# A change to a kernel

A Trainium2 kernel in raw Bass. Each change is traced through the code before it is run; then its result is given, and at the end why.

## The inputs

From the reference program:

~~~python
D_MODEL = 1024
BATCH = 1
SEQ = 512
DEPTH = 2
GRID_W = 64
CTX_LEN = 256
EPS = 1e-6
ROPE_BASE = 10000.0
CHUNK = 64
GLA_HEADS = 4
GLA_DK = D_MODEL // 16
GLA_DV = D_MODEL // 8
GLA_RANK = 16
GLA_TAU = 16.0
MLSTM_HEADS = 4
MLSTM_DH = D_MODEL // 8
MIX_WIDTH = GLA_HEADS * GLA_DV + MLSTM_HEADS * MLSTM_DH
EVEN_SIZES = (GLA_HEADS * GLA_DK, GLA_HEADS * GLA_DK, GLA_HEADS * GLA_DV, GLA_HEADS * GLA_DV, 2 * GLA_RANK,
              MLSTM_HEADS * MLSTM_DH, MLSTM_HEADS * MLSTM_DH, MLSTM_HEADS * MLSTM_DH, MLSTM_HEADS * MLSTM_DH,
              4 * MLSTM_HEADS)
EVEN_IN = sum(EVEN_SIZES)
NA_HEADS = 16
NA_DH = D_MODEL // NA_HEADS
NA_WIN_H = 8
NA_WIN_W = 16
D_FF = ((8 * D_MODEL // 3 + 255) // 256) * 256
FFN_CONV = 3
kernel_name = 'hybrid_gla_mlstm_natten_convffn_dit'
_drawn_inputs = setup_inputs
def setup_inputs(seed: int = 0) -> dict:
    key = jax.random.key(seed)
    ks = jax.random.split(key, 24)
    n_even = (DEPTH + 1) // 2
    n_odd = DEPTH // 2
    D = D_MODEL
    nrm = lambda k, shape, s: jax.random.normal(k, shape, jnp.float32) * s
    in_gate_b = nrm(ks[12], (n_even, 2, 1, MLSTM_HEADS), 0.1)
    fg_gate_b = jnp.linspace(3.0, 6.0, MLSTM_HEADS, dtype=jnp.float32)[None, None, None, :] + nrm(ks[13], (n_even, 2, 1, MLSTM_HEADS), 0.1)
    return {
        'x': nrm(ks[0], (BATCH, SEQ, D), 1.0),
        'c': nrm(ks[1], (BATCH, D), 1.0),
        'ctx': nrm(ks[2], (BATCH, CTX_LEN, D), 1.0),
        'c_ctx': nrm(ks[3], (D,), 1.0),
        'mod_w': nrm(ks[4], (DEPTH, D, 6 * D), 0.5 * D ** -0.5),
        'mod_b': nrm(ks[5], (DEPTH, 6 * D), 0.02),
        'norm_mix_w': 1.0 + nrm(ks[6], (DEPTH, D), 0.02),
        'norm_ffn_w': 1.0 + nrm(ks[7], (DEPTH, D), 0.02),
        'ev_w_in': nrm(ks[8], (n_even, D, EVEN_IN), D ** -0.5),
        'ev_w_out': nrm(ks[9], (n_even, MIX_WIDTH, D), MIX_WIDTH ** -0.5),
        'gla_a_up': nrm(ks[10], (n_even, 2, GLA_RANK, GLA_HEADS * GLA_DK), GLA_RANK ** -0.5),
        'gla_a_bias': nrm(ks[11], (n_even, 2, GLA_HEADS * GLA_DK), 0.1),
        'gla_norm_w': 1.0 + nrm(ks[14], (n_even, GLA_DV), 0.02),
        'ml_gate_bias': jnp.concatenate([in_gate_b, fg_gate_b], axis=2),
        'ml_norm_w': 1.0 + nrm(ks[15], (n_even, MLSTM_DH), 0.02),
        'na_w_qkv': nrm(ks[16], (n_odd, D, 3 * D), D ** -0.5),
        'na_w_out': nrm(ks[17], (n_odd, D, D), D ** -0.5),
        'na_rpb': nrm(ks[18], (n_odd, NA_HEADS, 2 * NA_WIN_H - 1, 2 * NA_WIN_W - 1), 0.05),
        'ffn_w_up': nrm(ks[19], (DEPTH, D, 2 * D_FF), D ** -0.5),
        'ffn_conv_w': nrm(ks[20], (DEPTH, FFN_CONV, D_FF), FFN_CONV ** -0.5),
        'ffn_conv_b': nrm(ks[21], (DEPTH, D_FF), 0.02),
        'ffn_w_down': nrm(ks[22], (DEPTH, D_FF, D), D_FF ** -0.5),
        'final_norm_w': 1.0 + nrm(ks[23], (D,), 0.02),
    }
def setup_inputs(seed=0):
    import zlib
    import numpy as np
    out = dict(_drawn_inputs(seed))
    spreads = {}
    factors = {'norm_mix_w': 6.264,
     'norm_ffn_w': 6.066,
     'gla_a_bias': 8.0,
     'gla_norm_w': 8.0,
     'ml_norm_w': 63.519,
     'na_rpb': 64.0,
     'ffn_conv_b': 8.0,
     'final_norm_w': 8.293}
    for name, (base, spread) in spreads.items():
        noise = np.random.default_rng([zlib.crc32(name.encode()), seed]).standard_normal(out[name].shape)
        drawn = base * np.exp(spread * noise) if base else spread * noise
        out[name] = __import__('jax').numpy.asarray(drawn.astype(out[name].dtype))
    for name, factor in factors.items():
        out[name] = (out[name] * factor).astype(out[name].dtype)
    return out
~~~

## The kernel

This version passes the check below. Parts that the changes do not touch are left out, as marked.

~~~python
from contextlib import ExitStack, contextmanager
import numpy as np
import concourse.bass as bass
from concourse import mybir
ALU = mybir.AluOpType
ACT = mybir.ActivationFunctionType
AX_X = mybir.AxisListType.X
F32 = mybir.dt.float32
F32R = mybir.dt.float32r
P = 128
D = 1024
KT = D // P
N_CTX, N_LAT = 256, 512
N_TOK = N_CTX + N_LAT
CTX, LAT = slice(0, N_CTX), slice(N_CTX, N_TOK)
TILES = N_TOK // P
# ... lines 17 to 19 left out
GLA_DK, ML_DH = 64, 128
HEADS = 4
# ... lines 22 to 29 left out
FT = D_FF // P
M_GROUP = 4
BLOCK = 1024
RAW_SLOTS, SPLIT_SLOTS = 4, 2
N_IN, N_V, N_OUT, N_UP, N_DOWN, N_QK = 21, 8, 8, 2 * FT, FT, 16
N_FIRST = 5
# ... lines 36 to 53 left out
MOD_TILES = 2 * MOD_PARTS * KT
MOD_FIRST = 2 * KT
S_MIX = MOD_TILES - MOD_FIRST
S_NO_CTX = 8 * KT - MOD_FIRST
assert S_MIX % 4 == 0 and S_UP0 + 40 < S_MIX < S_DOWN0
NEG = -1e30
V_NMIX, V_NFFN, V_NFIN = 0, 16, 32
V_MODB = 40
V_GLAN, V_MLN = V_MODB + MOD_TILES, V_MODB + MOD_TILES + 1
V_ABIAS = V_MLN + 1
V_CONV = V_ABIAS + 4
V_GATEB = V_CONV + 2 * FT * 4
V_CCOL = V_GATEB + 2
V_N = V_CCOL + 2 * KT
def raw_index(s):
    return 2 * s if s < S_MIX else S_MIX + s
# ... lines 70 to 91 left out
        self.sem, self.base, self.k, self.per, self.i = sem, 0, 0, 0, 0
# ... lines 93 to 96 left out
        self.whole, self.base = whole, base
    def at(self, n):
        return self.whole.sem, self.base + n
# ... lines 100 to 102 left out
    def one(self, signal):
        signal.k += 1
        self.newest = signal
        return signal.sem, 1
    def last(self):
        return self.newest.sem, self.newest.count()
# ... lines 109 to 119 left out
def build(nc, xT, start_d, vecs, consts_d, rope_d, reset_d, a_up_d, na_bias_d, c_rows, weights, rows_d, outT):
    ctx = ExitStack()
    with ctx:
        SB0 = 16512
        T = N_TOK * 4
        place = [SB0]
        def at(name, shape, off, dt=F32):
            assert off % 32 == 0
            return nc.alloc_sbuf_tensor_at(name, shape, dt, offset=off)
# ... lines 129 to 142 left out
        ident = take("ident", [P, P])
        ones = take("ones", [P, P])
        vec = take("vec", [P, V_N])
        modm = take("modm", [P, MOD_TILES, 2])
        amod = take("amod", [P, 4, KT, 2])
        epsc = take("epsc", [P, 1])
        rt = take("rt", [P, TILES])
        sc_one = take("sc_one", [P, KT])
# ... lines 151 to 153 left out
        ar = place[0]
        AR_END = 229344
        def norm_buffers(name, off):
            return (at(name + "_sq", [P, 2, N_TOK], off), at(name + "_nt", [P, 2, N_TOK], off + 2 * T),
                    at(name + "_acc", [P, N_TOK], off + 4 * T))
        first_norm = norm_buffers("first_norm", ar)
        later_norm = norm_buffers("later_norm", ar + FT * T)
        fout = at("fout", [P, KT, N_LAT], ar + 5 * T)
        shrow = at("shrow", [P, D], ar + 5 * T)
        start_w = at("start_w", [P, 2, KT, BLOCK], ar + 5 * T + 4096)
        mqk = at("mqk", [P, 8, N_TOK], ar)
        cum = at("cum", [P, 4, N_TOK], ar)
        rW = at("rW", [64, N_TOK], ar + 3 * T)
        rA = at("rA", [64, N_TOK], ar + 4 * T)
        rB = at("rB", [64, N_TOK], ar + 5 * T)
        rP = at("rP", [64, N_TOK], ar + 6 * T)
        rI = at("rI", [64, N_TOK], ar + 7 * T)
        gt = at("gt", [P, TILES, HEADS, P], ar + 8 * T)
        small = at("small", [P, N_TOK], ar + 8 * T)
        logs = [at(f"logs{i}", [P, N_TOK], ar + x * T) for i, x in enumerate((9, 6, 7))]
        reset = at("reset", [P, 2, N_TOK + 1], ar + 10 * T)
        x0 = ar + 12 * T + 32
# ... lines 176 to 205 left out
        sq = at("sq", [P, HEADS, P], cr + 14336)
# ... lines 207 to 229 left out
        ps = ctx.enter_context(nc.psum_tensor("ps", [P, 8, 512], F32))
        def sem(name):
            return Signal(ctx.enter_context(nc.semaphore(name)))
        vec_loaded, const_loaded, ident_loaded, out_stored, c_loaded = map(
            sem, ("vec_loaded", "const_loaded", "ident_loaded", "out_stored", "c_loaded"))
# ... lines 235 to 244 stand in the diff
        act_own, dve_own, pool_own = map(sem, ("act_own", "dve_own", "pool_own"))
        ones_ready, c_ready, pre_ready = map(sem, ("ones_ready", "c_ready", "pre_ready"))
        norm_root, norm_rt, norm_spread = map(sem, ("norm_root", "norm_rt", "norm_spread"))
        DIRECT = (KT - 1, KT - 1, 4, KT - 1, 4)
        acc_added, sq_ready_n, sq_summed, t_ready, u_hi, u_lo = map(sem, (
            "acc_added", "norm_sq_ready", "norm_sq_summed", "t_ready", "u_hi", "u_lo"))
        class Norm:
            def __init__(self, n, direct):
                self.cx_bank = 7 if n == 3 else 5
                self.sq, self.nt, self.acc = later_norm if n else first_norm
                self.direct = direct
# ... lines 256 to 262 left out
        norm = [Norm(n, direct) for n, direct in enumerate(DIRECT)]
        (in_act_took, in_dve_took, cx_took, xs_used, apre_done, apre_taken, apre_log, cum_ready, v_done, v_act, v_dve,
         rows_done, rows_taken, row_ln, row_args, row_exp, rows_stored, cols_turned, cols_taken,
         dec_exp, dec_ready, state_zero) = map(sem, (
# ... lines 267 to 269 left out
        ga_done, gsc_ready, gkt_done, gktok_ready, gkv_done, gS_ready, gT_ready, gi_done, go_taken = map(sem, (
            "ga_done", "gsc_ready", "gkt_done", "gktok_ready", "gkv_done", "gS_ready", "gT_ready", "gi_done", "go_taken"))
        mC_zero, ml_sc, ml_turned, lw_ready, mD_ready, mqs_ready, msc_ready, mks_ready = map(sem, (
            "mC_zero", "ml_sc", "ml_turned", "lw_ready", "mD_ready", "mqs_ready", "msc_ready", "mks_ready"))
        mC_ready, mh_done, mh_taken = map(sem, ("mC_ready", "mh_done", "mh_taken"))
        rP_loaded = [sem(f"rP_loaded{i}") for i in range(2)]
        rI_loaded = [sem(f"rI_loaded{i}") for i in range(2)]
        sq_ready, sq_added, rms_root, rms_ready, g_scaled, m_scaled = map(sem, (
            "sq_ready", "sq_added", "rms_root", "rms_ready", "g_scaled", "m_scaled"))
        g_turned, g_gated, m_turned, m_gated, u_half, g_hi, g_lo, m_hi, m_lo = map(sem, (
# ... lines 280 to 323 left out
        def tile(i):
            return slice(P * i, P * i + P)
        def halves(t):
            return ((CTX, 1), (LAT, 0))
        def blocks(eng_loop, per, count, body, first=4, last=0):
# ... lines 329 to 351 left out
        def hid_at(k, i, toks, step=8):
            if isinstance(i, int):
                return hid[:, k + step * i, toks]
            return hid[:, bass.ds(i * step + k, 1), toks].rearrange("p a n -> p (a n)")
        def cx_bank(n):
            return ps[:, 2 if n % 2 == 0 else 7, 0:N_CTX]
        def lat_of(layer, g, mm):
            bank = 3 + mm if g == 0 else (0, 1, 3, 4)[mm] if layer == 0 else (0, 1, 2, 7)[mm]
            return ps[:, bank, :]
        def ctx_of(mm):
            return ps[:, (2, 7)[mm // 2], 256 * (mm % 2):256 * (mm % 2) + 256]
        block = ctx.enter_context(nc.Block())
# ... lines 364 to 369 stand in the diff
                    sp.wait_ge(used.sem, least + 4 * i)
                src = weights[r] if isinstance(i, int) else \
                    weights[bass.ds(i * turn + r, 1), :, :].rearrange("a p n -> (a p) n")
                sp.dma_start(raw[:, r % 4, :], src).then_inc(raw_loaded[r % 4].sem, 16)
            def run(a, b, used, least):
                turns = (b - a) // 4
                if turns > 1:
                    with sp.Fori(0, turns) as i:
                        for n in range(4):
                            load(a + n, i, used, least + n)
                    a, least = a + 4 * turns, least + 4 * turns
                for n in range(b - a):
                    load(a + n, 0, used, least + n)
            def load_scale(k):
# ... lines 384 to 409 stand in the diff
            sp.dma_start(reset[:, :, :], reset_d).then_inc(const_loaded.sem, 16)
# ... lines 411 to 426 stand in the diff
                sp.dma_start(outT[:, k, :], fout[:, k, :]).then_inc(out_stored.sem, 16)
            sp.wait_ge(out_stored.sem, 16 * KT)
        @block.gpsimd
        def _(pool):
            own = Own(pool)
            pool.memset(ones[:, :], 1.0).then_inc(*own.one(ones_ready))
            pool.memset(epsc[:, :], EPS).then_inc(*own.one(ones_ready))
            def low(s, i):
                pool.wait_ge(*own.last())
                pool.wait_ge(hi_ready.sem, s_count(s, i))
                pool.tensor_tensor(wsp[:, s % 2, 1, :], raw[:, raw_index(s) % 4, :],
# ... lines 438 to 445 stand in the diff
            pool.wait_ge(xs_used.sem, 12)
            pool.wait_ge(*own.last())
            pool.memset(mC[:, :, :, :], 0.0).then_inc(*own.one(mC_zero))
            def weigh(un):
                (n, z, i), b = UNITS[un], un % 2
# ... lines 451 to 453 left out
                pool.tensor_tensor(mD[:, b, :, :], mD[:, b, :, :],
                                   cmask[:, 2 + z, :].unsqueeze(1).to_broadcast([P, HEADS, P]), ALU.add)\
# ... lines 456 to 481 left out
        def _(act):
            own = Own(act)
            def high(s, i=0):
# ... lines 485 to 492 left out
                act.activation(wsp[:, s % 2, 0, :], raw[:, raw_s % 4, :], ACT.Copy).then_inc(*own.one(hi_ready))
            act.wait_ge(vec_loaded.sem, 16)
            act.activation(vec[:, V_CCOL:V_CCOL + 2 * KT], vec[:, V_CCOL:V_CCOL + 2 * KT], ACT.Silu)\
# ... lines 496 to 498 left out
            def square(q, k, toks, updated):
                act.wait_ge(*own.last())
                act.wait_ge(*updated)
                if 3 <= k and k - 2 < q.direct:
                    act.wait_ge(*q.acc_added.at(k - 2))
                elif k >= 3:
# ... lines 505 to 525 stand in the diff
                for k in range(KT):
                    act.wait_ge(*q.t_ready.at(k + 1))
                    act.wait_ge(*own.last())
                    if toks != LAT:
                        act.activation(u[:, k, 0, CTX], q.nt[:, k % 2, CTX], ACT.Identity, bias=B(k, 1))\
                           .then_inc(*own.one(act_own))
                    dst, src = u[:, k, 0, LAT], q.nt[:, k % 2, LAT]
                    if permute:
                        act.activation(src, src, ACT.Identity, bias=B(k, 0)).then_inc(*own.one(act_own))
                        act.wait_ge(*own.last())
                        act.activation(dst.rearrange("p (g r c) -> p r g c", g=8, c=8),
                                       src.rearrange("p (r g c) -> p r g c", g=8, c=8), ACT.Copy)\
                           .then_inc(*own.one(q.hi_ready.whole))
                    else:
                        act.activation(dst, src, ACT.Identity, bias=B(k, 0)).then_inc(*own.one(q.hi_ready.whole))
            def out_projection(s0, q, f, toks):
                for m in range(N_OUT):
                    act.wait_ge(block_used.sem, s0 + m + 1)
                    high(s0 + m + 2)
                    if m:
                        square(q, m - 1, toks, (f.out_updated.sem, m))
                square(q, KT - 1, toks, (f.out_updated.sem, KT))
            def shift(layer, part):
                return lambda k, r: modm[:, (layer * MOD_PARTS + part) * KT + k, r:r + 1]
# ... lines 550 to 561 stand in the diff
            def log_sigmoid_parts(parts, rows, out_signal):
                act.wait_ge(*own.last())
                for src, to in parts:
                    act.activation(to[0:rows, :], src, ACT.Abs).then_inc(*own.one(act_own))
                act.wait_ge(*own.last())
                for src, to in parts:
                    act.activation(to[0:rows, :], to[0:rows, :], ACT.Exp, scale=-1.0).then_inc(*own.one(act_own))
                act.wait_ge(*own.last())
                for src, to in parts:
                    act.activation(to[0:rows, :], to[0:rows, :], ACT.Ln, bias=1.0).then_inc(*own.one(out_signal))
            def decay_taken(zp):
                b = 3 + 2 * (zp % 2)
                act.wait_ge(apre_done.sem, zp + 1)
                for t, bank, w in ((LAT, b, N_LAT), (CTX, b + 1, N_CTX)):
                    act.wait_ge(*own.last())
                    act.activation(cum[:, zp, t], ps[:, bank, 0:w], ACT.Identity,
                                   bias=vec[:, V_ABIAS + zp:V_ABIAS + zp + 1]).then_inc(*own.one(apre_taken))
# ... lines 579 to 582 left out
            def rows_evict():
                act.wait_ge(rows_done.sem, 2)
                for row, b, col in ((rA, 3, 0), (rB, 5, 1)):
                    for t, bank, w in ((LAT, b, N_LAT), (CTX, b + 1, N_CTX)):
                        act.wait_ge(*own.last())
                        act.activation(row[:, t], ps[0:64, bank, 0:w], ACT.Identity,
                                       bias=vec[0:64, V_GATEB + col:V_GATEB + col + 1]).then_inc(*own.one(rows_taken))
            def decay_exps(zp):
                act.wait_ge(cum_ready.sem, zp + 1)
                act.wait_ge(*own.last())
                act.activation(qd[:, zp, :], cum[:, zp, :], ACT.Exp, scale=1.0 / GLA_TAU).then_inc(*own.one(act_own))
                act.activation(kd[:, zp, :], cum[:, zp, :], ACT.Exp, scale=-1.0 / GLA_TAU).then_inc(*own.one(act_own))
# ... lines 595 to 600 left out
            def row_exps():
# ... lines 602 to 605 left out
                act.activation(rB[:, :], rB[:, :], ACT.Exp, scale=-1.0).then_inc(*own.one(row_exp))
# ... lines 607 to 652 left out
            for b in range(N_V):
# ... lines 654 to 668 left out
                for i in range(0, TILES, 2):
                    act.wait_ge(v_done.sem, TILES * cg + i + 1)
                    act.wait_ge(*own.last())
                    out, src = (dst[:, i, :], ps[:, i, :]) if cg == 0 else \
# ... lines 673 to 676 left out
            def states_decayed(s, c):
# ... lines 678 to 681 left out
                for z in range(2):
                    for p in range(GLA_PAIRS):
                        act.activation(gS[:, z, c, p, :], gT[:, z, p, :], ACT.Copy,
                                       scale=gdec[:, 2 * z + p, before(s, z, c):before(s, z, c) + 1])\
# ... lines 686 to 716 left out
            def squared(which, i):
                src = (gt, ml_t)[which]
# ... lines 719 to 730 left out
            def scaled(which, i, turn):
# ... lines 732 to 734 left out
                for hd in range(HEADS):
                    act.activation(dst[:, i, hd, :], dst[:, i, hd, :], ACT.Copy,
                                   scale=rms[:, stat(which, i), hd:hd + 1])\
# ... lines 738 to 794 left out
            def feed_forward(q, layer, s_up, s_down, toks):
                lo, w = (0, CW) if layer == 0 else (L0C, N_LAT)
                cv = V_CONV + layer * FT * 4
                def up(n, i):
                    j, par = n // 2, (n // 2) % 2
                    if n % 2 == 0:
# ... lines 801 to 815 left out
                        act.activation(conv[:, par, lo:lo + w], apad[:, par, lo + 1:lo + 1 + w], ACT.Identity,
                                       bias=c(3), scale=c(1)).then_inc(*own.one(q.c_ready))
# ... lines 818 to 898 left out
            for p in range(N_NA + 4):
# ... lines 900 to 916 left out
                if p >= 7 and p % 4 == 3:
                    m = (p - 7) // 4
                    act.wait_ge(o_done.sem, 2 * m + 2)
                    for n, (out, hi, lo) in enumerate(tokens_of(m)):
                        act.activation(hi, out, ACT.Copy).then_inc(*own.one(y_hi if n else act_own))
# ... lines 922 to 926 left out
        def _(dve):
            own = Own(dve)
            def modulate(m, i, cols=2):
# ... lines 930 to 934 left out
                for col in range(cols - 1, -1, -1):
                    out = modm[:, m, col:col + 1] if isinstance(i, int) else \
                        modm[:, bass.ds(i * 4 + m, 1), col:col + 1].rearrange("p a b -> p (a b)")
                    dve.scalar_tensor_tensor(out=raw[:, r % 4, :] if col == 0 else left[:, :], in0=raw[:, r % 4, :],
                                             scalar=1.0, in1=c[:, col, :], op0=ALU.mult, op1=ALU.mult,
                                             accum_out=out).then_inc(*own.one(mod_done if col == 0 else pre_ready))
            def take_mod(a, b):
                dve.wait_ge(*own.last())
                bias = vec[:, V_MODB + a:V_MODB + b].unsqueeze(2).to_broadcast([P, b - a, 2])
                dve.tensor_tensor(modm[:, a:b, :], modm[:, a:b, :], bias, ALU.add).then_inc(*own.one(dve_own))
            def norm_scale(idx):
# ... lines 946 to 948 left out
                w = vec[:, w0:w0 + KT].unsqueeze(2).to_broadcast([P, KT, 2])
                dve.wait_ge(*own.last())
                dve.scalar_tensor_tensor(out=amod[:, idx, :, :], in0=modm[:, sc:sc + KT, :], scalar=1.0, in1=w,
                                         op0=ALU.add, op1=ALU.mult).then_inc(*own.one(dve_own))
            def add_squares(q, k, toks):
                dve.wait_ge(*q.sq_ready.at(k + 1))
                dve.wait_ge(*own.last())
                dve.tensor_tensor(q.acc[:, toks], q.acc[:, toks], q.sq[:, k % 2, toks], ALU.add)\
                   .then_inc(*own.one(q.acc_added.whole))
            def normalise(q, idx, B, toks, permute=False):
                first = toks.start // P
# ... lines 960 to 966 stand in the diff
                    for k in range(KT):
                        dve.wait_ge(*own.last())
                        dve.scalar_tensor_tensor(out=fout[:, k, :], in0=h[:, k, LAT],
                                                 scalar=vec[:, V_NFIN + k:V_NFIN + k + 1], in1=spread[0],
                                                 op0=ALU.mult, op1=ALU.mult).then_inc(*own.one(q.t_ready.whole))
                    return
                for k in range(KT + 1):
                    if k < KT:
                        dve.wait_ge(*own.last())
                        for t, r in parts:
                            dve.scalar_tensor_tensor(out=q.nt[:, k % 2, t], in0=h[:, k, t],
                                                     scalar=amod[:, idx, k, r:r + 1], in1=spread[r],
                                                     op0=ALU.mult, op1=ALU.mult)\
                               .then_inc(*own.one(q.t_ready.whole if r == 0 else dve_own))
                    if k >= 1:
                        e = k - 1
                        dve.wait_ge(*q.hi_ready.at(e + 1))
                        dve.wait_ge(*own.last())
                        for t, r in parts:
                            src, hi, dst = q.nt[:, e % 2, t], u[:, e, 0, t].bitcast(F32), u[:, e, 1, t]
                            if permute and r == 0:
                                grid = lambda x: x.rearrange("p (g r c) -> p r g c", g=8, c=8)
                                dve.tensor_tensor(grid(dst), src.rearrange("p (r g c) -> p r g c", g=8, c=8),
                                                  grid(hi), ALU.subtract).then_inc(*own.one(q.lo_ready.whole))
                            else:
                                dve.scalar_tensor_tensor(out=dst, in0=src, scalar=B(e, r), in1=hi, op0=ALU.add,
                                                         op1=ALU.subtract)\
                                   .then_inc(*own.one(q.lo_ready.whole if r == 0 else dve_own))
            def shift(layer, part):
                return lambda k, r: modm[:, (layer * MOD_PARTS + part) * KT + k, r:r + 1]
            def scale_of(k):
                dve.wait_ge(sc_loaded[k].sem, 16)
                dve.wait_ge(*own.last())
                for col in (1, 0):
                    dve.scalar_tensor_tensor(out=start_w[:, 0, k, :] if col == 0 else left[:, :],
                                             in0=start_w[:, 0, k, :], scalar=1.0, in1=c_both[:, col, :],
                                             op0=ALU.mult, op1=ALU.mult, accum_out=modm[:, KT + k, col:col + 1])\
                       .then_inc(*own.one(mod_done if col == 0 else pre_ready))
                dve.wait_ge(*own.last())
                dve.scalar_tensor_tensor(out=amod[:, 0, k, :], in0=modm[:, KT + k, :], scalar=sc_one[:, k:k + 1],
# ... lines 1007 to 1030 stand in the diff
                        dve.wait_ge(*own.last())
                        for t, r in ((CTX, 1), (LAT, 0)):
                            dve.scalar_tensor_tensor(out=u[:, e, 1, t], in0=q.nt[:, e % 2, t], scalar=B(e, r),
                                                     in1=u[:, e, 0, t].bitcast(F32), op0=ALU.add, op1=ALU.subtract)\
                               .then_inc(*own.one(q.lo_ready.whole if r == 0 else dve_own))
            dve.memset(modm[:, :, :], 0.0).then_inc(*own.one(dve_own))
            dve.wait_ge(vec_loaded.sem, 16)
            dve.tensor_scalar(sc_one[:, :], vec[:, V_MODB + KT:V_MODB + 2 * KT], 1.0, None, ALU.add)\
               .then_inc(*own.one(dve_own))
# ... lines 1040 to 1049 left out
            def running_sum(zp):
# ... lines 1051 to 1053 left out
                dve.scalar_tensor_tensor(out=log[:, :], in0=cum[:, zp, :], scalar=0.0, in1=log[:, :],
                                         op0=ALU.min, op1=ALU.subtract).then_inc(*own.one(dve_own))
# ... lines 1056 to 1059 left out
                else:
                    dve.tensor_tensor_scan(cum[:, zp, ::-1], reset[:, 0, N_TOK:0:-1], log[:, ::-1], 0.0,
                                           ALU.mult, ALU.add).then_inc(*own.one(cum_ready))
            def turned(n):
# ... lines 1064 to 1068 left out
                dve.scalar_tensor_tensor(out=dst, in0=ps[:, n % 2, :], scalar=q_scale(n), in1=rope[:, cos, :],
                                         op0=ALU.mult, op1=ALU.mult).then_inc(*own.one(in_dve_took))
                dve.wait_ge(*own.last())
                dve.scalar_tensor_tensor(out=xs[:, :], in0=xs[:, :], scalar=q_scale(n), in1=rope[:, sin, :],
                                         op0=ALU.mult, op1=ALU.mult).then_inc(*own.one(dve_own))
# ... lines 1074 to 1146 left out
            for b in range(N_V):
# ... lines 1148 to 1165 left out
                for i in range(1, TILES, 2):
                    dve.wait_ge(v_done.sem, TILES * cg + i + 1)
                    dve.wait_ge(*own.last())
                    out, src = (dst[:, i, :], ps[:, i, :]) if cg == 0 else \
# ... lines 1170 to 1225 left out
            def numerators(un):
# ... lines 1227 to 1242 left out
                for hd in range(HEADS):
                    dst, src, w = ml_t[:, i, hd, :], out(hd, 0, ML_DH), mden[:, hd // 2, hd % 2:hd % 2 + 1]
# ... lines 1245 to 1454 left out
            dve.memset(nab[:, :, :, 0:N_CTX], 0.0).then_inc(*own.one(nab_zero))
# ... lines 1456 to 1460 left out
            for p in range(N_NA + 4):
                if p < N_NA:
                    j = p % NA_TILES
                    dve.wait_ge(bias_loaded[j].sem, 16 * (p // NA_TILES + 1))
                    for e in range(2 * p, 2 * p + 2):
# ... lines 1466 to 1469 left out
                        dve.tensor_tensor_reduce(out=nas[:, x, :], in0=ps[:, 2 * (p % 2) + par, :], in1=nab[:, j, par, :],
                                                 scale=-1.0, scalar=-NEG, op0=ALU.add, op1=ALU.min,
                                                 accum_out=nast[:, x, 0:1]).then_inc(*own.one(s_biased))
                if 1 <= p <= N_NA:
                    x = 2 * (p - 1) % NA_SLOTS
                    dve.wait_ge(p_exp.sem, 2 * p)
                    dve.reciprocal(nast[:, x:x + 2, 2], nast[:, x:x + 2, 1]).then_inc(*own.one(dve_own))
# ... lines 1477 to 1480 left out
                if p >= 7 and p % 4 == 3:
                    m = (p - 7) // 4
                    dve.wait_ge(y_hi.sem, m + 1)
                    for n, (out, hi, lo) in enumerate(tokens_of(m)):
                        dve.tensor_tensor(lo, out, hi.bitcast(F32), ALU.subtract).then_inc(*own.one(y_lo if n else dve_own))
            add_out(ffn[1], S_OUT1, 1, LAT)
            normalise(norm[3], 3, shift(1, 3), LAT)
            feed_forward(ffn[1], 1, S_UP1, S_DOWN1, LAT)
            normalise(norm[4], None, None, LAT)
# ... lines 1490 to 1496 stand in the diff
                    pe.wait_ge(*q.sq_ready.at(k + 1))
                    if k == q.direct - 1:
                        src = q.acc
                        if k:
                            pe.wait_ge(*q.acc_added.at(k))
                    else:
                        src = q.sq[:, k % 2, :]
                    for i in range(first, TILES):
                        mm = pe.matmul(ps[:, q.cx_bank, 2 * i:2 * i + 2], src[:, tile(i)], ones[:, 0:2],
# ... lines 1506 to 1516 stand in the diff
                for k in range(KT):
                    if ready is not None:
                        pe.wait_ge(*ready.at(k + 1))
                    for a, (wp, xp) in enumerate(PASSES):
                        w = wsp[:, s % 2, wp, tile(k)]
                        first, last = k == 0 and a == 0, k == KT - 1 and a == 2
                        if cx is not None:
                            pe.matmul(cx, w, x[:, k, xp, CTX], start=first, stop=last)
                        mm = pe.matmul(lat, w, x[:, k, xp, toks], start=first, stop=last)
                mm.then_inc(*own.one(block_used))
            def tokens(s, b, taken, done):
# ... lines 1528 to 1536 left out
                                           start=(k == 0 and a == 0), stop=(k == KT - 1 and a == 2),
                                           skip_group_check=True)
                        if k == KT - 1:
                            mm.then_inc(*own.one(done))
                if b < 3:
                    mm.then_inc(*own.one(block_used))
# ... lines 1543 to 1558 stand in the diff
                for o in range(2):
                    mm = pe.matmul(ps[0:2, 3 + o, :], vec[:, V_CCOL + 2 * k:V_CCOL + 2 * k + 2],
# ... lines 1561 to 1577 stand in the diff
                if k == 0:
                    pe.wait_ge(lo_ready.sem, s + 1)
                    if n >= 2:
                        pe.wait_ge(in_act_took.sem, n - 1)
                    if 3 <= n <= 14:
                        pe.wait_ge(in_dve_took.sem, n - 2)
                for a, (wp, xp) in enumerate(PASSES):
                    first, last = k == 0 and a == 0, k == KT - 1 and a == 2
                    mm = pe.matmul(ps[:, n % 2, :], wsp[:, s % 2, wp, tile(k)], u[:, k, xp, LAT], start=first, stop=last,
# ... lines 1587 to 1613 left out
            def first_part(n, k):
                if k == 0:
                    pe.wait_ge(lo_ready.sem, n + 1)
                if n == 0:
                    pe.wait_ge(*norm[0].lo_ready.at(k + 1))
                for a, (wp, xp) in enumerate(PASSES):
                    first, last, w = k == 0 and a == 0, k == KT - 1 and a == 2, wsp[:, n, wp, tile(k)]
# ... lines 1621 to 1649 left out
            for cg in range(2):
                first = lambda i: [(in_act_took, N_FIRST), (in_dve_took, N_FIRST - 1), (rows_taken, 4), (cx_took, N_FIRST)]
# ... lines 1652 to 1707 left out
            def columns(kind):
                pe.wait_ge(row_exp.sem, 3)
                src = (rW, rA, rB)[kind]
# ... lines 1711 to 1779 left out
            def out_first(m, ks):
                s = S_OUT0 + m
                pe.wait_ge(lo_ready.sem, s + 1)
                for k in ks:
                    for a, (wp, xp) in enumerate(PASSES):
                        w = wsp[:, s % 2, wp, tile(k)]
                        first, last = k == 0 and a == 0, k == KT - 1 and a == 2
# ... lines 1787 to 1842 left out
            def feed_forward(q, n, layer, s_up, s_down, toks):
# ... lines 1844 to 1850 left out
                def down_part(b, kk, mm_, lat, cx):
                    g, first = b // (FT // 2), b % (FT // 2) == 0 and kk == 0
# ... lines 1853 to 1863 left out
                def down(b):
                    g, first = b // (FT // 2), b % (FT // 2) == 0
# ... lines 1866 to 1905 left out
            for cg in range(2):
                first = lambda i: [(qk_taken, N_QK)]
# ... lines 1908 to 1928 left out
            def turn(p):
# ... lines 1930 to 2012 left out
def kernel(**inputs):
# ... lines 2014 to 2020 left out
    at = np.concatenate([[0], np.cumsum(sizes)])
# ... lines 2022 to 2031 left out
    def up(w):
        a, b = column_blocks(w[:, :D_FF]), column_blocks(w[:, D_FF:])
        return np.stack([a, b], axis=1).reshape(2 * FT, P, BLOCK)
    qkv = g["na_w_qkv"][0]
    stream += [up(g["ffn_w_up"][0]), row_blocks(g["ffn_w_down"][0])]
    stream += [column_blocks(qkv[:, :2 * D]), row_blocks(qkv[:, 2 * D:]), column_blocks(g["na_w_out"][0])]
    stream += [up(g["ffn_w_up"][1]), row_blocks(g["ffn_w_down"][1])]
    stream = np.concatenate(stream, axis=0)
    mods = np.concatenate([g["mod_w"][l].T.reshape(-1, P, D) for l in range(2)], axis=0)
# ... lines 2041 to 2047 stand in the diff
        vecs[:, V_NMIX + KT * l:V_NMIX + KT * l + KT] = by_part(g["norm_mix_w"][l])
        vecs[:, V_NFFN + KT * l:V_NFFN + KT * l + KT] = by_part(g["norm_ffn_w"][l])
        vecs[:, V_MODB + 48 * l:V_MODB + 48 * l + 48] = by_part(g["mod_b"][l])
        cv = np.stack([by_part(g["ffn_conv_w"][l, t]) for t in range(3)] + [by_part(g["ffn_conv_b"][l])], axis=2)
        vecs[:, V_CONV + 4 * FT * l:V_CONV + 4 * FT * l + 4 * FT] = cv.reshape(P, 4 * FT)
    vecs[:, V_NFIN:V_NFIN + KT] = by_part(g["final_norm_w"])
    vecs[:, V_GLAN] = g["gla_norm_w"][0]
    vecs[:, V_MLN] = g["ml_norm_w"][0]
    vecs[:, V_ABIAS:V_ABIAS + 4] = by_part(g["gla_a_bias"][0].reshape(-1))
# ... lines 2057 to 2077 left out
~~~

## The check

Each version is built for the chip and then run in the instruction-level simulator with its race detector on. The run must end, and the outputs must be finite and agree with the reference within bounds. A version can fail by a data race, a semaphore race, a deadlock, NaN or inf, wrong values, a read of memory that it has not written, or a refusal by the build. The simulator fills memory that was never written with NaN and refuses most reads of bytes that still belong to an earlier tile.

## Change 1, to the kernel above

~~~diff
--- before.py
+++ after.py
@@ -235,10 +235,11 @@
         x_again = [sem(f"x_again{i}") for i in range(2)]
         raw_loaded = [sem(f"raw_loaded{i}") for i in range(RAW_SLOTS)]
         x_loaded = [sem(f"x_loaded{i}") for i in range(4)]
-        sc_loaded = [sem(f"sc_loaded{i}") for i in range(KT)]
+        sc_loaded = [sem(f"sc_loaded{i}") for i in range(6)]
         sh_loaded = [sem(f"sh_loaded{i}") for i in range(KT // 2)]
         ccol_ready, sh_done, shrow_ready, sh_turned, sh_ready = map(sem, (
             "ccol_ready", "sh_done", "shrow_ready", "sh_turned", "sh_ready"))
+        sc_done, scrow_ready, sc_turned = map(sem, ("sc_done", "scrow_ready", "sc_turned"))
         bias_loaded = [sem(f"bias_loaded{i}") for i in range(NA_TILES)]
         hi_ready, lo_ready, block_used = map(sem, ("hi_ready", "lo_ready", "block_used"))
         mod_done = sem("mod_done")
@@ -364,6 +365,7 @@
         @block.sync
         def _(sp):
             sp.dma_start(vec[:, :], vecs).then_inc(vec_loaded.sem, 16)
+            sp.dma_start(ident[:, :], consts_d[:, 0:P]).then_inc(ident_loaded.sem, 16)
             sp.dma_start(c_both[:, :, :], c_rows).then_inc(c_loaded.sem, 16)
             def load(r, i, used, least, turn=4):
                 if used is not None:
@@ -384,26 +386,32 @@
                 sp.dma_start(start_w[:, 0, k, :], start_d[:, 0, k, :]).then_inc(sc_loaded[k].sem, 16)
             def load_x(j):
                 sp.dma_start(h[:, 2 * j:2 * j + 2, :], xT[:, 2 * j:2 * j + 2, :]).then_inc(x_loaded[j].sem, 16)
+            def load_shift(j):
+                sp.dma_start(start_w[:, 1, 2 * j:2 * j + 2, :], start_d[:, 1, 2 * j:2 * j + 2, :])\
+                  .then_inc(sh_loaded[j].sem, 16)
+            def load_scales(j):
+                sp.dma_start(start_w[:, 0, 4 + 2 * j:6 + 2 * j, :], start_d[:, 0, 4 + 2 * j:6 + 2 * j, :])\
+                  .then_inc(sc_loaded[4 + j].sem, 16)
             load_scale(0)
+            load_shift(0)
             load_scale(1)
             load_x(0)
             load_x(1)
             load_scale(2)
             load_x(2)
             load_x(3)
+            load_shift(1)
             load_scale(3)
-            for j in range(KT // 2):
-                sp.dma_start(start_w[:, 1, 2 * j:2 * j + 2, :], start_d[:, 1, 2 * j:2 * j + 2, :])\
-                  .then_inc(sh_loaded[j].sem, 16)
+            load_shift(2)
+            load_shift(3)
+            load_scales(0)
             load(raw_index(0), 0, None, 0)
-            sp.dma_start(ident[:, :], consts_d[:, 0:P]).then_inc(ident_loaded.sem, 16)
+            load_scales(1)
             load(raw_index(1), 0, None, 0)
-            for k in range(4, KT):
-                load_scale(k)
             for s in range(2):
                 load(raw_index(s) + 1, 0, None, 0)
-            sp.wait_ge(mod_done.sem, KT)
-            sp.wait_ge(sh_turned.sem, 1)
+            sp.wait_ge(mod_done.sem, HEADS)
+            sp.wait_ge(sc_turned.sem, 1)
             sp.dma_start(rope[:, :, :], rope_d).then_inc(const_loaded.sem, 16)
             sp.dma_start(sel[:, :, :], consts_d[:, P:2 * P].rearrange("p (a b) -> p a b", a=2)).then_inc(const_loaded.sem, 16)
             sp.dma_start(cmask[:, :, :], consts_d[:, 2 * P:6 * P].rearrange("p (a b) -> p a b", a=4)).then_inc(const_loaded.sem, 16)
@@ -411,16 +419,16 @@
             sp.dma_start(aup[:, :, :], a_up_d).then_inc(const_loaded.sem, 16)
             for s in range(2, 4):
                 load(raw_index(s), 0, lo_ready, s - 1)
-                load(raw_index(s) + 1, 0, mod_done, KT + s - 1)
+                load(raw_index(s) + 1, 0, mod_done, HEADS + s - 1)
             with sp.Fori(0, (S_MIX - 4) // 4) as i:
                 for s in range(4, 8):
                     load(raw_index(s), i, lo_ready, s - 1, turn=8)
-                    load(raw_index(s) + 1, i, mod_done, KT + s - 1, turn=8)
+                    load(raw_index(s) + 1, i, mod_done, HEADS + s - 1, turn=8)
             for s in range(S_MIX, S_MIX + 4):
                 if s % 2 == 0:
                     load(raw_index(s), 0, lo_ready, S_MIX - 1 + (s - S_MIX) // 2)
                 else:
-                    load(raw_index(s), 0, mod_done, S_MIX + KT - 1 + (s - S_MIX) // 2)
+                    load(raw_index(s), 0, mod_done, S_MIX + HEADS - 1 + (s - S_MIX) // 2)
             run(raw_index(S_MIX + 4), raw_index(S_END), lo_ready, S_MIX + 1)
             for k in range(KT):
                 sp.wait_ge(*norm[4].t_ready.at(k + 1))
@@ -438,8 +446,8 @@
                                    wsp[:, s % 2, 0, :].bitcast(F32), ALU.subtract).then_inc(*own.one(lo_ready))
             low(0, 0)
             low(1, 0)
-            pool.wait_ge(mod_done.sem, KT)
-            pool.wait_ge(sh_turned.sem, 1)
+            pool.wait_ge(mod_done.sem, HEADS)
+            pool.wait_ge(sc_turned.sem, 1)
             pool.memset(mv[:, :, :, ML_DH:ML_DH + 1], 1.0).then_inc(*own.one(ones_ready))
             for s in range(2, s_feat(P2_FIRST) + 2):
                 low(s, 0)
@@ -505,21 +513,15 @@
                     act.wait_ge(*q.sq_summed.at(k - q.direct))
                 dst = q.sq[:, k % 2, toks] if k else q.acc[:, toks]
                 act.activation(dst, h[:, k, toks], ACT.Square).then_inc(*own.one(q.sq_ready.whole))
-            def roots_of_all(q):
-                act.wait_ge(ones_ready.sem, 2)
-                act.wait_ge(*q.sq_summed.at(KT - q.direct + 1))
-                act.wait_ge(*own.last())
-                act.activation(q.acc[:, LAT], ps[:, 6, :], ACT.Sqrt, bias=epsc[:, 0:1], scale=1.0 / D)\
-                   .then_inc(*own.one(act_own))
-                act.activation(q.acc[:, CTX], ps[:, q.cx_bank, 0:N_CTX], ACT.Sqrt, bias=epsc[:, 0:1], scale=1.0 / D)\
-                   .then_inc(*own.one(norm_root))
-            def normalise(q, B, toks, permute=False):
+            def root(q, toks):
                 first = toks.start // P
                 act.wait_ge(ones_ready.sem, 2)
                 act.wait_ge(*q.sq_summed.at(KT - q.direct + 1))
                 act.wait_ge(*own.last())
                 act.activation(rt[:, first:], ps[:, q.cx_bank, 2 * first:2 * TILES:2], ACT.Sqrt, bias=epsc[:, 0:1],
                                scale=1.0 / D).then_inc(*own.one(norm_root))
+            def normalise(q, B, toks, permute=False):
+                root(q, toks)
                 if B is not None:
                     high_parts(q, B, toks, permute)
             def high_parts(q, B, toks, permute=False):
@@ -550,12 +552,15 @@
             all_tokens = slice(0, N_TOK)
             for k in range(KT):
                 square(norm[0], k, all_tokens, (x_loaded[k // 2].sem, 16))
-            roots_of_all(norm[0])
+            root(norm[0], all_tokens)
             high(0)
             act.wait_ge(sh_done.sem, 1)
             act.wait_ge(*own.last())
             act.activation(shrow[0:2, 0:512], ps[0:2, 3, :], ACT.Copy).then_inc(*own.one(act_own))
             act.activation(shrow[0:2, 512:1024], ps[0:2, 4, :], ACT.Copy).then_inc(*own.one(shrow_ready))
+            act.wait_ge(sc_done.sem, 1)
+            act.wait_ge(sh_turned.sem, 1)
+            act.activation(shrow[0:2, 0:512], ps[0:2, 7, :], ACT.Copy).then_inc(*own.one(scrow_ready))
             high(1)
             act.wait_ge(sh_ready.sem, 1)
             high_parts(norm[0], shift(0, 0), all_tokens)
@@ -960,7 +965,7 @@
                 dve.wait_ge(norm_root.sem, q.turn)
                 dve.wait_ge(*own.last())
                 dve.reciprocal(rt[:, first:], rt[:, first:]).then_inc(*own.one(norm_rt))
-                dve.wait_ge(norm_spread.sem, q.turn - 1)
+                dve.wait_ge(norm_spread.sem, q.turn)
                 spread = {0: ps[:, 6, :], 1: ps[:, q.cx_bank, 0:N_CTX]}
                 parts = ((CTX, 1), (LAT, 0)) if toks != LAT else ((LAT, 0),)
                 if idx is None:
@@ -1007,24 +1012,33 @@
                                          in1=vec[:, V_NMIX + k:V_NMIX + k + 1].to_broadcast([P, 2]),
                                          op0=ALU.add, op1=ALU.mult).then_inc(*own.one(dve_own))
             def first_operand(q, B):
+                spread = {0: ps[:, 6, :], 1: ps[:, q.cx_bank, 0:N_CTX]}
                 dve.wait_ge(norm_root.sem, q.turn)
                 dve.wait_ge(*own.last())
-                dve.reciprocal(q.acc[:, :], q.acc[:, :]).then_inc(*own.one(norm_rt))
+                dve.reciprocal(rt[:, :], rt[:, :]).then_inc(*own.one(norm_rt))
+                dve.wait_ge(norm_spread.sem, q.turn)
                 for k in range(KT + 1):
                     if k < KT:
                         dve.wait_ge(*own.last())
                         for t, r in ((CTX, 1), (LAT, 0)):
                             dve.scalar_tensor_tensor(out=q.nt[:, k % 2, t], in0=h[:, k, t],
-                                                     scalar=amod[:, 0, k, r:r + 1], in1=q.acc[:, t],
+                                                     scalar=amod[:, 0, k, r:r + 1], in1=spread[r],
                                                      op0=ALU.mult, op1=ALU.mult)\
                                .then_inc(*own.one(q.t_ready.whole if r == 0 else dve_own))
+                    if k == 2:
+                        dve.wait_ge(sc_turned.sem, 1)
+                        dve.tensor_tensor(modm[:, KT + 4:2 * KT, :], ps[:, 4, 0:8].rearrange("p (k r) -> p k r", r=2),
+                                          sc_one[:, 4:KT].unsqueeze(2).to_broadcast([P, 4, 2]), ALU.add)\
+                           .then_inc(*own.one(dve_own))
+                        dve.wait_ge(*own.last())
+                        dve.tensor_tensor(amod[:, 0, 4:KT, :], modm[:, KT + 4:2 * KT, :],
+                                          vec[:, V_NMIX + 4:V_NMIX + KT].unsqueeze(2).to_broadcast([P, 4, 2]), ALU.mult)\
+                           .then_inc(*own.one(dve_own))
                     if k == 1:
                         dve.wait_ge(sh_turned.sem, 1)
                         dve.tensor_tensor(modm[:, 0:KT, :], ps[:, 3, 0:2 * KT].rearrange("p (k r) -> p k r", r=2),
                                           vec[:, V_MODB:V_MODB + KT].unsqueeze(2).to_broadcast([P, KT, 2]), ALU.add)\
                            .then_inc(*own.one(sh_ready))
-                    if 1 <= k <= 4:
-                        scale_of(k + 3)
                     if k >= 1:
                         e = k - 1
                         dve.wait_ge(*q.hi_ready.at(e + 1))
@@ -1490,7 +1504,7 @@
         @block.tensor
         def _(pe):
             own = Own(pe)
-            def normalise(q, toks):
+            def sums(q, toks):
                 first = toks.start // P
                 pe.wait_ge(ones_ready.sem, 2)
                 for k in range(q.direct - 1, KT):
@@ -1506,11 +1520,16 @@
                                        start=(k == q.direct - 1 and i == first), stop=(k == KT - 1),
                                        skip_group_check=True)
                     mm.then_inc(*own.one(q.sq_summed.whole))
+            def spread(q, toks):
+                first = toks.start // P
                 pe.wait_ge(norm_rt.sem, q.turn)
                 for i in range(first, TILES):
                     out = ps[:, q.cx_bank, tile(i)] if i < N_CTX // P else ps[:, 6, tile(i - N_CTX // P)]
                     mm = pe.matmul(out, rt[:, i:i + 1].to_broadcast([P, P]), ident[:, :], start=True, stop=True)
                 mm.then_inc(*own.one(norm_spread))
+            def normalise(q, toks):
+                sums(q, toks)
+                spread(q, toks)
             PASSES = ((0, 0), (0, 1), (1, 0))
             def features(s, i, lat, cx, x, ready=None, toks=LAT):
                 pe.wait_ge(lo_ready.sem, s_count(s, i))
@@ -1543,16 +1562,6 @@
                 else:
                     pe.wait_ge(done.sem, done.count())
                     pe.nop().then_inc(*own.one(block_used))
-            def sums_of_all(q):
-                pe.wait_ge(ones_ready.sem, 2)
-                for k in (KT - 2, KT - 1):
-                    pe.wait_ge(*q.sq_ready.at(k + 1))
-                    if k == KT - 2:
-                        pe.wait_ge(*q.acc_added.at(k))
-                    src = q.acc if k == KT - 2 else q.sq[:, k % 2, :]
-                    for t, out in ((LAT, ps[:, 6, :]), (CTX, ps[:, q.cx_bank, 0:N_CTX])):
-                        mm = pe.matmul(out, ones[:, :], src[:, t], start=(k == KT - 2), stop=(k == KT - 1))
-                    mm.then_inc(*own.one(q.sq_summed.whole))
             def shift_part(k):
                 if k % 2 == 0:
                     pe.wait_ge(sh_loaded[k // 2].sem, 16)
@@ -1561,17 +1570,35 @@
                                    start_w[:, 1, k, 512 * o:512 * o + 512], start=(k == 0), stop=(k == KT - 1))
                 if k == KT - 1:
                     mm.then_inc(*own.one(sh_done))
+            def scale_part(k):
+                if k % 4 == 0:
+                    pe.wait_ge(sc_loaded[4 + k // 4].sem, 16)
+                mm = pe.matmul(ps[0:2, 7, :], vec[:, V_CCOL + 2 * k:V_CCOL + 2 * k + 2], start_w[:, 0, 4 + k // 2, 512 * (k % 2):512 * (k % 2) + 512],
+                               start=(k == 0), stop=(k == KT - 1))
+                if k == KT - 1:
+                    mm.then_inc(*own.one(sc_done))
             pe.wait_ge(ccol_ready.sem, 1)
-            for k in range(2):
+            for k in range(4):
                 shift_part(k)
-            sums_of_all(norm[0])
-            for k in range(2, KT):
-                shift_part(k)
+            sums(norm[0], slice(0, N_TOK))
+            shift_part(4)
+            shift_part(5)
             pe.wait_ge(ident_loaded.sem, 16)
+            spread(norm[0], slice(0, N_TOK))
+            shift_part(6)
+            shift_part(7)
+            for k in range(4):
+                scale_part(k)
             pe.wait_ge(shrow_ready.sem, 1)
             for k in range(KT):
                 mm = pe.transpose(ps[:, 3, 2 * k:2 * k + 2], shrow[0:2, tile(k)], ident[0:2, 0:2])
             mm.then_inc(*own.one(sh_turned))
+            for k in range(4, KT):
+                scale_part(k)
+            pe.wait_ge(scrow_ready.sem, 1)
+            for k in range(4):
+                mm = pe.transpose(ps[:, 4, 2 * k:2 * k + 2], shrow[0:2, tile(k)], ident[0:2, 0:2])
+            mm.then_inc(*own.one(sc_turned))
             def project(q):
                 n, k = q // KT, q % KT
                 s = s_feat(n)
@@ -2041,7 +2068,9 @@
     mixed = np.stack([stream[:S_MIX], mods[MOD_FIRST:]], axis=1).reshape(-1, P, BLOCK)
     weights = np.concatenate([mixed, stream[S_MIX:]], axis=0)
     shifts = g["mod_w"][0][:, :D].reshape(KT, P, D)
-    start = np.stack([mods[KT:2 * KT], shifts]).transpose(2, 0, 1, 3)
+    scales = g["mod_w"][0][:, D + 512:2 * D].reshape(KT, P, 512).transpose(1, 0, 2).reshape(P, 4, D)
+    scales = np.concatenate([mods[KT:KT + 4].transpose(1, 0, 2), scales], axis=1)
+    start = np.stack([scales, shifts.transpose(1, 0, 2)], axis=1)
     by_part = lambda v: v.reshape(-1, P).T
     vecs = np.zeros((P, V_N), np.float32)
     for l in range(2):
~~~

### Trace

1. Hunks in order.
- Semaphores: `sc_loaded` shrinks to 6; new `sc_done`, `scrow_ready`, `sc_turned`.
- SP: `ident` load moves up; `load_shift`, `load_scales` (slots 4+2j..5+2j of `start_w[:,0]`, `sc_loaded[4+j]`); waits become `mod_done >= HEADS`, `sc_turned >= 1`; stream thresholds KT→HEADS.
- Pool: the same two waits.
- ACT: `roots_of_all` removed, `root` split off and used for norm[0] (reads bank 5, writes `rt`); new copy from bank 7 into `shrow[0:2,0:512]`, raising `scrow_ready`.
- DVE: `norm_spread` wait `q.turn-1`→`q.turn`; `first_operand` uses `rt` and banks 5, 6; new k==2 block reads bank 4, writes `modm[:,12:16]`, `amod[:,0,4:8]`; `scale_of(4..7)` removed.
- PE: `normalise` split into `sums` and `spread`; `sums_of_all` removed; `scale_part` into bank 7; transposes into bank 4.
- Host: `start[:,0]` rebuilt.

2. Layout of the scales. `mod_w[0][:,1536:2048]` reshaped (8,128,512), transposed to (128,8,512), reshaped (128,4,1024): slot 4+k//2, half k%2 holds contraction tile k. `scale_part(k)` reads `start_w[:,0,4+k//2, 512*(k%2):…]`: k=0 slot 4 low half, k=3 slot 5 high, k=7 slot 7 high. Columns 1536..2047 are modulation tiles 12..15, that is `KT+4..2*KT`. The stationary operand is the one `shift_part` uses. The output `[2,512]` fp32 fills one bank. The layouts match.

3. Load waits. `k%4==0`: k=0 waits `sc_loaded[4]` (slots 4, 5, for k=0..3); k=4 waits `sc_loaded[5]` (slots 6, 7). Each of the six semaphores has one DMA and is waited at 16. `shift_part` waits `sh_loaded[k//2]` at even k, also one DMA each. `spread` reads `ident` after `pe.wait_ge(ident_loaded.sem, 16)`.

4. `mod_done` counts. `scale_of` raises it once per call; four calls are removed, which leaves 4 = HEADS, given that calls 0..3 stand in omitted lines 1040–1049. The first stream wait, s=2, is HEADS+1=5, the first `modulate`; before it was KT+1=9. Every printed threshold shifts by 4. The waits in `modulate` (930–934) and on ACT (485–492) are left out.

5. Norm counts. `sums(norm[0])` with direct=7 runs k=6 (`acc`, waits `sq_ready.at(7)`, `acc_added.at(6)`) and k=7, raising `sq_summed` twice, as `sums_of_all` did; `root` waits `at(8-7+1)=2`. One `start=True` at k=6, i=0 clears the bits of bank 5; tiles i=1..5 use disjoint columns 2i:2i+2, overwrite at k=6 and add at k=7. That is the idiom the Trainium skill, "PSUM — Partial Sum Buffer", gives for groups sharing a bank. `norm_spread` now counts norm[0] as well, so the n-th norm waits `q.turn`, matching `norm_root` and `norm_rt`. `spread` overwrites bank 5 only after `norm_rt`, which follows `norm_root`, which follows ACT's read.

6. Is there a cycle? PE: shifts, `spread` (needs DVE's reciprocal), `sh_done`, scale 0..3, `shrow_ready`, `sh_turned`, scale 4..7, `sc_done`, `scrow_ready`, `sc_turned`. ACT: `root`, `high(0)`, shift copies, scale copy, `high(1)`, `high_parts`. DVE k=1 waits `hi_ready.at(1)`, which ACT raises after the scale copy; that copy needs only PE progress that is independent of DVE by then. DVE k=2 waits `sc_turned`, already reachable. Pool's `low(1)` needs `high(1)`, which needs nothing from Pool but its opening memsets (`ones_ready`). No cycle forms.

7. Banks 3 and 4, and `shrow`. The bank-4 transposes wait `scrow_ready`; ACT's bank-4 read raised `shrow_ready`, which PE waited on earlier. The new write of `shrow[0:2,0:512]` follows `sh_turned`, so PE's reads of it are finished. It also overlaps ACT's first copy to the same bytes, which raised only `act_own`; PE waited on the second copy, and the Trainium skill, "PSUM — Partial Sum Buffer", states the ScalarE queue is strict FIFO. PE's reads sit between the two writes through `shrow_ready` and `sh_turned`. While PE writes banks 7 and 4, DVE reads 5, 6 and 3, all different banks.

8. The k==2 block. It follows the k=2 `scalar_tensor_tensor` pair, which writes `nt`, with no operand in common. `modm[:,12:16]` was last written by the opening memset, long since covered by `own.last()` waits. It holds value+bias+1 through `sc_one`, is read after `dve.wait_ge(*own.last())`, and is multiplied by the norm weight. `scale_of` computes (modm+sc_one)·w, the same product. `amod[:,0,4]` is first read at k=4 after `own.last()`. One input lies in PSUM, which is legal.

9. Later writers of banks 3–7. Before the change norm[0]'s banks 5 and 6 were free once ACT's roots finished; now DVE reads them until k=7 raises `t_ready.at(8)`. The next PE work is `first_part(n,k)`, where n==0 waits `norm[0].lo_ready.at(k+1)` for each k. At k=0 that proves only DVE's loop trip 1: the multiplies for k=0, 1 and the bank-3 read. DVE still reads banks 5 and 6 for k=2..7 and bank 4 at k=2. The question is which banks `first_part` writes from k=0.

10. The printed helpers give latent outputs in `ps[:, n%2]` (banks 0, 1) and context outputs through `cx_bank(n)`, banks 2 and 7. `first_part` indexes `wsp[:, n]`, so n is 0 or 1, which maps to banks 0, 2 and 1, 7. Its matmul lines (1621–1649) are left out. Bank 7 was last read by ACT's scale copy, and PE has waited `scrow_ready` before `sc_turned`, so that reuse is ordered. Banks 3–6 are next written by the decay and rows matmuls, in omitted lines; if those sit after the end of `first_part(0,7)`, `lo_ready.at(8)` covers all DVE reads.

11. Reuse of `start_w` and `shrow` bytes. `shrow` starts at ar+5T=ar+15360; `start_w` spans ar+19456 to ar+84992. `reset` (ar+30720) and buffers from x0 (ar+36896) overlap it. SP and Pool overwrite them after `mod_done>=4` and `sc_turned>=1`. `mod_done` covers DVE's reads of slots 0..3. `sc_turned` is the last transpose, after all `scale_part` and `shift_part` matmuls; the Trainium skill, "TensorE: Matmul & The Clock Gate", states matmuls finish in program order. ACT and DVE writers into that range (`mqk`, `xs`) follow PE projections that come later still.

12. Removed waits. `roots_of_all` carried `ones_ready`, `sq_summed`, `own.last()`; `root` keeps all three. `scale_of(4..7)` carried `sc_loaded` waits, now on PE. The removed calls also raised `pre_ready` four times and wrote `left`; any fixed wait on `pre_ready` would lie in omitted lines, and no printed line waits on it. The `acc` reads by DVE in `first_operand` and the writes of it in `roots_of_all` vanish, so PE's read in `sums` is its last use.

13. Weighing. The layout, counts and orderings in the printed lines close. The riskiest new access is DVE's prolonged read of banks 5 and 6 during `first_part`, closed by the bank choice 0/1/2/7 and `pe.wait_ge(*norm[0].lo_ready.at(k + 1))`. Next come unseen thresholds on `mod_done` or `pre_ready`, which would hang. No printed line shows a fault, so a pass is expected.

Verdict before the run: it passes the check (chance of passing: 66 in 100).

### Result

The version passed the check. It also gave the right result on a Trainium2 chip.

## Why change 1 passed

A near version read memory that it had not written, or went out of bounds:

~~~text
RuntimeError: Attempt to read data for sbuf tensor start_s_74 (id: 31) accessed memory that's potentially conflicting with
  - start_w_73 (line 128, 
~~~

From that version to this one:

~~~diff
--- before.py
+++ after.py
@@ -162,5 +162,4 @@
         shrow = at("shrow", [P, D], ar + 5 * T)
         start_w = at("start_w", [P, 2, KT, BLOCK], ar + 5 * T + 4096)
-        start_s = at("start_s", [P, KT, 512], ar + 5 * T + 4096 + 4 * BLOCK * 4)
         mqk = at("mqk", [P, 8, N_TOK], ar)
         cum = at("cum", [P, 4, N_TOK], ar)
@@ -1575,5 +1574,5 @@
                 if k % 4 == 0:
                     pe.wait_ge(sc_loaded[4 + k // 4].sem, 16)
-                mm = pe.matmul(ps[0:2, 7, :], vec[:, V_CCOL + 2 * k:V_CCOL + 2 * k + 2], start_s[:, k, :],
+                mm = pe.matmul(ps[0:2, 7, :], vec[:, V_CCOL + 2 * k:V_CCOL + 2 * k + 2], start_w[:, 0, 4 + k // 2, 512 * (k % 2):512 * (k % 2) + 512],
                                start=(k == 0), stop=(k == KT - 1))
                 if k == KT - 1:
~~~

The most fragile place is the new operand of `scale_part`: bytes that a DMA writes in one shape and TensorE reads in another. `load_scales(j)` writes `start_w[:, 0, 4 + 2 * j:6 + 2 * j, :]` under the name `start_w`. The passing version reads them under that same name: `start_w[:, 0, 4 + k // 2, 512 * (k % 2):512 * (k % 2) + 512]`, after `sc_loaded[4 + k // 4]`. The host's `reshape(P, 4, D)` puts contraction tile k in slot 4+k//2, half k%2.

The near version read through a second tensor, `start_s`, of shape `[P, KT, 512]` at `ar + 5 * T + 4096 + 4 * BLOCK * 4`. That offset is 16384 bytes into `start_w`, and 8 × 512 × 4 = 16384 bytes cover exactly slots 4 to 7. Addresses and waits were the same in both versions, but no instruction wrote under the name `start_s`.

The deciding rule comes from the check and the message: most reads, this matmul operand's among them, are refused while the bytes belong to another tensor, here `start_s_74` "potentially conflicting with" `start_w_73`. Since both operands name the same bytes, the near version would likely be right on a chip; not run.

The trace in hindsight. Steps 2 and 3 decided it: slot, half and semaphore recount correctly for k=0, 3, 4, 7, and step 2 quotes the read through `start_w`. Neither step states that write and read share one tensor name, the property the near version lacked. Step 11's offsets 15360, 19456, 84992, 30720, 36896 recount. Step 4 rested on left-out `scale_of(0..3)` calls, step 10 on the unseen banks of `first_part` and later writers of banks 3 to 6, step 11's last sentence on unseen writers, step 12 on unseen `pre_ready` waits. The pass settles these for the check: no hang, no race reported.

To carry over. When a change reads DMA-loaded SBUF bytes in a new shape, check that the read slices the tensor the DMA wrote, not a second tensor allocated at the same offset, and map a few indices from the host layout to the slice by hand.
